# A change to a kernel

A Trainium2 kernel in raw Bass. Each change is traced through the code before it is run; then its result is given, and at the end why.

## The inputs

From the reference program:

~~~python
D_MODEL = 1024
BATCH = 1
SEQ = 1024
DEPTH = 1
GRID_W = 64
CTX_LEN = 256
HEAD_DIM = 64
A_HEADS = 8
A_KV_HEADS = 2
A_WINDOW = 128
A_BLOCK = 128
B_HEADS = 8
NA_MAX_KH = 8
NA_KW = 16
NA_ROW_BLOCK = 2
A_WIDTH = A_HEADS * HEAD_DIM
A_KV_WIDTH = A_KV_HEADS * HEAD_DIM
B_WIDTH = B_HEADS * HEAD_DIM
MIX_WIDTH = A_WIDTH + B_WIDTH
IN_COLS = A_WIDTH + 2 * A_KV_WIDTH + 3 * B_WIDTH
FFN_HIDDEN = -(-8 * D_MODEL // (3 * 256)) * 256
N_MOD = 6
ROPE_BASE = 10000.0
EPS = 1e-6
CHUNK = 64
N_MIXERS = 4
GLA_HEADS = 4
GLA_DK = (D_MODEL // 2) // GLA_HEADS
GLA_DV = D_MODEL // GLA_HEADS
GLA_GATE_RANK = 16
GLA_TAU = 16.0
GLA_IN = 2 * GLA_HEADS * GLA_DK + 2 * GLA_HEADS * GLA_DV + GLA_GATE_RANK
POOL_WINDOWS = (2, 4, 8, 16)
POOL_GROUPS = len(POOL_WINDOWS)
POOL_GW = D_MODEL // POOL_GROUPS
SSD_DINNER = 2 * D_MODEL
SSD_HEADDIM = 64
SSD_HEADS = SSD_DINNER // SSD_HEADDIM
SSD_GROUPS = 4
SSD_HPG = SSD_HEADS // SSD_GROUPS
SSD_STATE = 128
SSD_CONV = 4
SB_HEADS = 16
def setup_inputs(seed=0):
    out = dict(first_inputs(seed))
    for name, value in second_inputs(seed + 1).items():
        if name != "x":
            out[name + "_2"] = value
    return out
def setup_inputs(seed=0):
    import zlib
    import numpy as np
    out = dict(_drawn_inputs(seed))
    spreads = {}
    factors = {'norm1_g': 3.813,
     'qn_a': 8.0,
     'kn_a': 8.0,
     'sink_a': 8.0,
     'qn_b': 8.0,
     'kn_b': 8.0,
     'rpb_b': 8.0,
     'on_a': 3.027,
     'on_b': 3.03,
     'ffn_norm_w_2': 4.519,
     'final_norm_w_2': 2.851,
     'gla_norm_w_2': 5.305,
     'ffn_conv_b_2': 4.504}
    for name, (base, spread) in spreads.items():
        noise = np.random.default_rng([zlib.crc32(name.encode()), seed]).standard_normal(out[name].shape)
        drawn = base * np.exp(spread * noise) if base else spread * noise
        out[name] = __import__('jax').numpy.asarray(drawn.astype(out[name].dtype))
    for name, factor in factors.items():
        out[name] = (out[name] * factor).astype(out[name].dtype)
    return out
~~~

## The kernel

This version passes the check below. Parts that the changes do not touch are left out, as marked.

~~~python
from contextlib import ExitStack
import numpy as np
import concourse.bass as bass
from concourse import mybir
F = mybir.dt.float32
R = mybir.dt.float32r
BF = mybir.dt.bfloat16
ALU = mybir.AluOpType
ACT = mybir.ActivationFunctionType
AX = mybir.AxisListType.X
KB = 1024
BIG = 1.0e30
C_ID, C_ONE, C_BLK, C_PERM, C_SUF, C_DV, C_ML, C_MR = [128 * i for i in range(8)]
C_IND = 1024
C_EPS = 1026
C_N = 1032
V_BMOD, V_N1, V_QA, V_KA, V_QB, V_KB, V_ONA, V_ONB = 0, 48, 56, 57, 58, 59, 60, 64
V_N2, V_MIX, V_FFN, V_FIN, V_GLN, V_CW, V_CB = 68, 76, 84, 92, 100, 108, 240
V_N = 288
# ... lines 20 to 22 left out
LOG_EXP = "natural_log_exp_and_others"
NPAIR, NSLAB, NHID = 22, 44, 22
# ... lines 25 to 32 left out
KT = (4, 4, 3)
A0 = (0, 8, 16)
NU_ = 7 * len(KT)
# ... lines 36 to 45 left out
def down_at(u, i):
    return NP + 4 * u + i
# ... lines 48 to 55 left out
        self.sem, self.at, self.n = sem, {}, 0
    def mark(self, event):
        self.n += 1
        assert self.at.setdefault(event, self.n) == self.n, event
        return self.sem, 1
    def __call__(self, event):
        return self.sem, self.at[event]
class Landing:
    def __init__(self, sems, per=1):
        self.sems, self.per = sems, per
    def inc(self, n):
        return self.sems[n % len(self.sems)], 16
    def __call__(self, n):
        return self.sems[n % len(self.sems)], 16 * self.per * (n // len(self.sems) + 1)
class Slots:
    def __init__(self, n):
        self.n, self.i, self.of, self.back, self.held = n, 0, {}, [[] for _ in range(n)], None
    def take(self, e, name, *back):
        if self.i % self.n == self.held:
            self.i += 1
        j = self.i % self.n
        self.i += 1
        for signal, event in self.back[j]:
            e.wait_ge(*signal(event))
        self.of[name], self.back[j] = j, list(back)
        return j
class Counting:
    def take(self, *args, **kwargs):
        return self
# ... lines 85 to 126 left out
def halves_of(tag):
    return (1, 0) if tag in ("nm", "out") else (0, 1)
def res_event(res, m, final=True):
    return (res, 1) if final and m == 7 else res
def build(nc, T, out):
    o = 16512
    def at(name, off, shape, dt):
        return nc.alloc_sbuf_tensor_at(name, shape, dt, offset=off)
    cst = at("cst", o, [128, C_N], F); o += C_N * 4
    vec = at("vec", o, [128, V_N], F); o += V_N * 4
# ... lines 137 to 154 left out
    AH = o
    hh = at("hh", o, [128, 8, 1024], R); o += 32 * KB
    hl = at("hl", o, [128, 8, 1024], R); o += 32 * KB
    U = o
# ... lines 159 to 176 left out
    EPS = cst[:, C_EPS:C_EPS + 1]
    ONE = cst[:, C_ONE:C_ONE + 128]
# ... lines 179 to 216 left out
    xt = at("xt", U, [128, 8, 1024], F)
    x2 = at("x2", U + 32 * KB, [128, 1024], F)
    sqt = at("sqt", U + 36 * KB, [128, 2, 1024], F)
    rs2 = at("rs2", U + 32 * KB, [128, 1024], F)
    tt_ = at("tt_", U + 48 * KB, [128, 3, 1024], F)
    ph = [at(f"ph{z}", a, [128, 4, 512], R) for z, a in enumerate([AH + 16 * KB, V + 76 * KB, V + 92 * KB])]
    pl = [at(f"pl{z}", a + 8 * KB, [128, 4, 512], R) for z, a in enumerate([AH + 16 * KB, V + 76 * KB, V + 92 * KB])]
    xq_ = {c: at("xq" + c, a, [128, 4, 512], F) for c, a in
           (("11", V + 60 * KB), ("21", V + 68 * KB), ("12", AH), ("22", AH + 8 * KB), ("t1", V + 32 * KB))}
    wq_at = [[V + 56 * KB, V + 58 * KB, A_RAW + 8 * KB, A_RAW + 10 * KB], [A_RAW + 2 * KB * i for i in range(4)]]
# ... lines 227 to 232 stand in the diff
    gq = at("gq", U + 32 * KB, [128, 4, 1024], F)
    gd = at("gd", U + 48 * KB, [128, 8, 512], F)
    gst = at("gst", U + 64 * KB, [128, 8, 256], F)
    gt2 = at("gt2", U + 72 * KB, [128, 2, 1024], F)
    gsq = at("gsq", U + 80 * KB, [128, 2, 1024], F)
    gz = at("gz", U + 88 * KB, [128, 512], F)
    ge = at("ge", U + 90 * KB, [128, 512], F)
    glr = at("glr", U + 92 * KB, [32, 1024], F)
    wg2 = at("wg2", U + 96 * KB, [32, 512], F)
    grs = at("grs", U + 104 * KB, [128, 1024], F)
    go_ = at("go_", U + 88 * KB, [128, 2, 2, 1024], F)
    ub = at("ub", U, [128, 4, 1026], F)
    tg = at("tg", U + 4 * 4104, [128, 2, 1024], F)
    tv = at("tv", U + 4 * 4104 + 8 * KB, [128, 2, 1024], F)
    rs3 = at("rs3", U + 92 * KB, [128, 1024], F)
    def flat(x):
        return x.rearrange("p a b -> p (a b)")
    def by_column(x):
        return x.rearrange("p (c r) -> p r c", r=16)
    def by_row(x):
# ... lines 253 to 257 left out
    HALF = (slice(0, 512), slice(512, 1024))
    with ExitStack() as ctx:
        S = [ctx.enter_context(nc.psum_tensor(f"S{i}", [128, 1024], F)) for i in range(3)]
# ... lines 261 to 268 left out
        def landing(name, n, per=1):
            return Landing([sem(f"{name}{i}") for i in range(n)], per)
        l_const, l_crow, l_cs, l_cb, l_sink = (landing("l_" + n, 1, k) for n, k in
                                               (("const", 3), ("crow", 2), ("cs", 1), ("cb", 1), ("sink", 1)))
# ... lines 273 to 279 stand in the diff
        l_keep = landing("l_keep", 8)
        w_hi, w_lo = signal("w_hi"), signal("w_lo")
        made, summed, turned = signal("made"), signal("summed"), signal("turned")
        mod_made, l_turn = signal("mod_made"), landing("l_turn", 1, 8)
        scored, weighed, joined, swung = signal("scored"), signal("weighed"), signal("joined"), signal("swung")
        gated, held_g, kv_made, o_made = signal("gated"), signal("held_g"), signal("kv_made"), signal("o_made")
        a_set, a_sq, a_ln, a_rs, a_aff = (signal("a_" + n) for n in ("set", "sq", "ln", "rs", "aff"))
        a_vv, a_k, a_exp, a_pt, a_out, a_col = (signal("a_" + n) for n in ("vv", "k", "exp", "pt", "out", "col"))
        a_sink, a_osq, a_hh, a_act = (signal("a_" + n) for n in ("sink", "osq", "hh", "act"))
        a_gate, a_gd, a_v, a_q, a_o, a_gsq = (signal("a_" + n) for n in ("gate", "gd", "v", "q", "o", "gsq"))
        a_ub, a_tap, a_y = signal("a_ub"), signal("a_tap"), signal("a_y")
        d_mod, d_mv, d_xr, d_hh, d_hl, d_ev = (signal("d_" + n) for n in ("mod", "mv", "xr", "hh", "hl", "ev"))
        d_nrm, d_rp, d_set, d_ot, d_nm, d_pl = (signal("d_" + n) for n in ("nrm", "rp", "set", "ot", "nm", "pl"))
        d_rdn, d_mr, d_k, d_osc, d_res, d_y = (signal("d_" + n) for n in ("rdn", "mr", "k", "osc", "res", "y"))
        d_mul, d_dn, d_gz, d_gt, d_kd, d_st = (signal("d_" + n) for n in ("mul", "dn", "gz", "gt", "kd", "st"))
        d_gn, d_tap, d_fin = signal("d_gn"), signal("d_tap"), signal("d_fin")
# ... lines 296 to 298 left out
        p_out, p_osc, p_x2, p_gsq = (signal("p_" + n) for n in ("out", "osc", "x2", "gsq"))
        SL, ML = Slots(3), Slots(2)
# ... lines 301 to 329 left out
        def tile_done(tag, res, k, c=None):
            if tag not in ("nm", "out"):
                return d_res(res if c is None else (res, c))
            f = "f1" if tag == "nm" else "f2"
            return d_res((f, "x", k)) if k < 4 else d_dn((f, NU_ - 2 if c == 1 else NU_ - 1, k - 4))
# ... lines 335 to 372 left out
        def tensor_program(e):
            def step(w, name, kt, mm, k, j, hi, lo, jc=None, cx=None, each=None, parts=(0, 1, 2)):
                for n in parts:
# ... lines 376 to 378 left out
                    first, last = k == 0 and n == 0, k == kt - 1 and n == 2
# ... lines 380 to 611 left out
            def turn_out(k):
# ... lines 613 to 616 left out
                for half in range(2):
                    if k:
                        ML.take(e, ("turn", k, half), (a_hh, ("out", k, half)), (d_hl, ("out", k, half)))
                    dst = turned_out(k, half)
# ... lines 621 to 624 left out
            def sum_squares(tag):
                a = 0 if tag == "out" else 1
                j = SL.take(e, tag, (a_ln, (tag, halves_of(tag)[1])))
                e.wait_ge(*p_x2((tag, 6)))
                for r in HALF:
                    e.matmul(S[j][:, r], ONE, x2[:, r], start=True, stop=False)
                for c in halves_of(tag):
                    r = HALF[c]
                    e.wait_ge(*a_sq((tag, 7, c)))
                    e.matmul(S[j][:, r], ONE, sqt[:, a, r], start=False, stop=True).then_inc(*summed.mark((tag, c)))
# ... lines 635 to 648 left out
            def first_rows(f):
# ... lines 650 to 654 left out
                def row(s, k, xs=(0, 1, 2), hs=(0, 1)):
# ... lines 656 to 669 left out
                    if k % 4 == 3 and 2 in xs:
                        i.then_inc(*made.mark((f, n)))
# ... lines 672 to 682 left out
                for jm in range(2):
                    for signal_, event in ML.back[jm]:
                        e.wait_ge(*signal_(event))
# ... lines 686 to 692 stand in the diff
                    o, part = quarter(q, p), PART[p]
                    if t < NF + 6:
                        e.wait_ge(*row_free(f, t % 6 // 2))
# ... lines 696 to 709 left out
                    i.then_inc(*made.mark((f, t)))
# ... lines 711 to 722 left out
                for u, i in DOWN:
# ... lines 724 to 729 left out
                    elif p == 2 and g == 0:
                        e.wait_ge(*a_cp((f, "u2", i)))
                    else:
                        e.wait_ge(*d_dn((f, u - 1, i)))
                    e.wait_ge(*w_hi((f, n)))
                    e.wait_ge(*w_lo((f, n)))
                    for k in range(KT[g]):
# ... lines 737 to 739 left out
                        e.matmul(o, lo[:, k, :], ph[u % 3][:, k, :], start=False, stop=False, skip_group_check=not fresh)
                        if i == 0:
# ... lines 742 to 756 stand in the diff
                j = SL.take(e, ("turn", w), (d_kd, m) if kind == "gk" else (a_v, m))
                e.wait_ge(*d_gt(w))
# ... lines 759 to 762 left out
            gemm_pair((wl_, wv), (wl_, wv), *hi_lo("nm"), [[(d_gt, wl_)], [(d_gt, wv)]], mms=(16, 128), warm=18)
            jg = ML.take(e, "ends", (a_gd, "ends"))
            jd = SL.take(e, "decay", (d_gz, 7), (a_gd, 7))
            SL.held = jd
            Z, Dm = S[jd][:, 0:512], S[jd][:, 512:1024]
            def decay_z(i):
                if i == 0:
                    e.wait_ge(*d_gt(wl_))
                    e.wait_ge(*l_w2(0))
# ... lines 772 to 825 left out
            def head_sums(h):
# ... lines 827 to 829 left out
                e.matmul(S[j][:, 512:1024], cst[:, C_DV:C_DV + 128], gsq[:, 0, 512:1024], start=True, stop=True).then_inc(*summed.mark(("hs", h)))
# ... lines 831 to 852 left out
            for m in range(7):
                ready = (lambda k: a_hh(("go", k))) if m == 0 else None
                ready_lo = (lambda k: (p_hl if k % 2 else d_hl)(("go", k))) if m == 0 else None
# ... lines 856 to 863 stand in the diff
                    return
                n = 1024
                e.wait_ge(*l_raw(w))
                if w in (FIRST["gl"], FIRST["gl"] + 1):
                    e.wait_ge(*made(("f1", NB - 1)))
                elif w >= 2:
                    e.wait_ge(*made(w - 2))
                if w == FIRST["out"]:
                    e.wait_ge(*d_nm(NI - 1))
                e.activation(flat(wh[:, w % 2, :, :])[:, 0:n], raw[:, w % 3, 0:n], ACT.Copy).then_inc(*w_hi.mark(w))
# ... lines 874 to 877 left out
            e.activation(mrb[:, :], cst[:, C_MR:C_MR + 128], ACT.Copy).then_inc(*a_set.mark("masks"))
            for k in range(8):
# ... lines 880 to 883 left out
                if k >= 3:
                    e.wait_ge(*summed(("ms", k - 3)))
                e.activation(xq[:, k % 3, :], xw[:, k, :], ACT.Square).then_inc(*a_sq.mark(("ms", k)))
            j, jc = SL.of["ms"], ML.of["ms"]
            e.wait_ge(*summed(("ms", 7)))
# ... lines 889 to 894 left out
            for k in range(8):
# ... lines 896 to 898 left out
                e.activation(xk[:, 1024:1280], xk[:, 1024:1280], ACT.Identity,
                             bias=mv[:, M_CMOD + k:M_CMOD + k + 1]).then_inc(*a_aff.mark(("c", k)))
# ... lines 901 to 904 left out
            def unit_norm(u):
# ... lines 906 to 915 left out
                dst, w = unit_tile(u)
# ... lines 917 to 933 left out
                last = u
                if kind == "k":
                    last = ("c", u)
# ... lines 937 to 1032 left out
            def turn_out(k):
                g = vec[:, V_ONA + k:V_ONA + k + 1]
                for half in range(2):
                    e.wait_ge(*turned(("out", k, half)))
                    e.activation(token_order(hh[:, k, :], k, half), as_turned(k, half), ACT.Copy, scale=g).then_inc(*a_hh.mark(("out", k, half)))
            def square(tag, k, res):
                one = tag == "out"
                a = 0 if one else k % 2
                if k == 6:
                    e.preload_act_table_set(LOG_EXP)
                if k > 1 or (one and k > 0):
                    e.wait_ge(*p_x2((tag, k - (1 if one else 2))))
                if k == 7:
                    for c in halves_of(tag):
                        r = HALF[c]
                        e.wait_ge(*tile_done(tag, res, k, c))
                        e.activation(sqt[:, a, r], xt[:, k, r], ACT.Square).then_inc(*a_sq.mark((tag, 7, c)))
# ... lines 1050 to 1055 stand in the diff
                    r = HALF[c]
                    e.wait_ge(*summed((tag, c)))
                    e.activation(dst[:, r], S[j][:, r], ACT.Ln, bias=EPS).then_inc(*a_ln.mark((tag, c)))
                for c in halves_of(tag):
                    r = HALF[c]
# ... lines 1061 to 1067 stand in the diff
                    e.activation(hh[:, 0, r], tt_[:, TT[tag, 0], r], ACT.Copy).then_inc(*a_hh.mark((tag, 0) if c == halves_of(tag)[1] else (tag, 0, 0)))
                for k in range(1, 8):
                    e.wait_ge(*d_y((tag, k)))
                    e.activation(hh[:, k, :], tt_[:, TT[tag, k], :], ACT.Copy).then_inc(*a_hh.mark((tag, k)))
# ... lines 1072 to 1082 left out
            def block_hi(f, w0, n):
# ... lines 1084 to 1086 left out
                if n >= RING:
                    e.wait_ge(*made((f, n - RING)))
                elif n >= 2:
                    e.wait_ge(*made(w0 + (6 if n < 4 else 7)))
                x = block_src(f, n)
                e.activation(flat(wbh[wslot(f, n)][:, :, :])[:, 0:x.shape[1]], x, ACT.Copy).then_inc(*w_hi.mark((f, n)))
# ... lines 1093 to 1116 left out
            def gate(q, c):
# ... lines 1118 to 1120 left out
            def tap(q, s):
# ... lines 1122 to 1128 left out
                e.activation(buf[:, s, :], ub[:, 2 * (q % 2) + s, 2:1026], ACT.Identity, scale=vec[:, V_CW + 88 + n:V_CW + 89 + n],
                             bias=vec[:, V_CB + n:V_CB + n + 1]).then_inc(*a_tap.mark(("f2", q, s)))
# ... lines 1131 to 1159 left out
            def part_x_hi(f, u, c):
                g, p = u // 7, DOWN_ORDER[u % 7]
                k0, k1 = chunks(u)[c]
                e.wait_ge(*made((f, AT[NPAIR - 1, (5, 2, 6)[u]] if u < 3 else down_at(u - 3, 3))))
                if p in (1, 2, 3):
                    e.wait_ge(*l_hl(part_index(f, g, {1: 0, 2: 1, 3: 3}[p])))
                else:
                    e.wait_ge(*d_t((f, "sum", g, p, c)))
                e.activation(ph[u % 3][:, k0:k1, :], part_raw(u)[:, k0:k1, :], ACT.Copy).then_inc(*a_th.mark((f, "x", u, c)))
            def ffn(f, w0, tag, shift, out_tag):
# ... lines 1170 to 1207 left out
                if f == "f2":
                    tap(0, 0)
                    tap(0, 1)
                    e.wait_ge(*made((f, FIRST_BLOCKS.index((3, 1)))))
                    for h in range(2):
                        e.activation(ub[:, 3, 2 + 512 * h:514 + 512 * h], M[h][:, :], ACT.Copy).then_inc(*a_ub.mark((f, 3, h)))
# ... lines 1214 to 1224 left out
                for t in range(NF + (4 if f == "f2" else 0), NP):
                    after(f, w0, t)
# ... lines 1227 to 1232 stand in the diff
                    n = down_at(u, i)
                    if u == 0:
# ... lines 1235 to 1248 stand in the diff
            split_hi(FIRST["gl"] + 1)
            normed("nm")
            def turn_kv(w):
                kind, m = PLAN[w]
                if kind == "gv":
                    e.wait_ge(*turned(w))
                    if m == 0:
                        e.wait_ge(*l_spill(0))
                    e.activation(vo[:, m // 2, :, 128 * (m % 2):128 * (m % 2) + 128],
                                 S[SL.of["turn", w]][:, :].rearrange("p (a b) -> p a b", b=128), ACT.Copy).then_inc(*a_v.mark(m))
            jd, jg = SL.of["decay"], ML.of["ends"]
            Z, Dm = S[jd][:, 0:512], S[jd][:, 512:1024]
            def decay(i):
# ... lines 1262 to 1264 left out
                e.activation(ge[:, :], ge[:, :], ACT.Exp, scale=-1.0).then_inc(*a_gate.mark(("exp", i)))
                e.wait_ge(*a_gate(("exp", i)))
                e.activation(ge[:, :], ge[:, :], ACT.Ln, bias=1.0).then_inc(*a_gate.mark(("ln", i)))
                e.wait_ge(*held_g(("d", i)))
                e.activation(gd[:, i, :], Dm, ACT.Exp).then_inc(*a_gd.mark(i))
# ... lines 1270 to 1322 left out
            for m in range(4):
# ... lines 1324 to 1326 left out
                e.wait_ge(*made(w))
                e.activation(gq[:, m, :], S[SL.of[w]][:, :], ACT.Copy, scale=float(128 ** -0.5)).then_inc(*a_q.mark(m))
            def form(k):
# ... lines 1330 to 1332 left out
                e.activation(hh[:, k, :], vo_part(k), ACT.Copy).then_inc(*a_hh.mark(("go", k)))
            for m in range(8):
# ... lines 1335 to 1340 left out
                e.wait_ge(*made(w))
# ... lines 1342 to 1346 left out
            w0 = FIRST["go"]
            split_hi(w0 + 2)
# ... lines 1349 to 1355 stand in the diff
            e.tensor_scalar(mv[:, M_QB:M_QB + 1], vec[:, V_QB:V_QB + 1], -0.125, None, ALU.mult)
            e.tensor_scalar(mv[:, M_KB:M_KB + 1], vec[:, V_KB:V_KB + 1], -1.0, None, ALU.mult).then_inc(*d_mv.mark("qg"))
            last = None
            for n in range(16 - NPM):
# ... lines 1360 to 1362 left out
                for i in range(2):
                    c = (M_RAW, M_CMOD)[i] + NPM + n
                    if last is not None:
                        e.wait_ge(*d_mod(last))
                    last = (n, i)
                    e.tensor_tensor_reduce(mjk[:, :], mtl[:, n, :], crow[:, i, :], 1.0, 0.0, ALU.mult, ALU.add,
                                           mv[:, c:c + 1]).then_inc(*d_mod.mark(last))
            mp = M[ML.of["mod"]][:, 0:2 * NPM].rearrange("p (m c) -> p c m", c=2)
            e.wait_ge(*d_mod(last))
# ... lines 1372 to 1375 left out
            e.tensor_tensor(mv[:, M_CMOD:M_CMOD + NPM], mp[:, 1, :], vec[:, V_BMOD:V_BMOD + NPM], ALU.add).then_inc(*d_mv.mark("cmod"))
            e.wait_ge(*d_mv("cmod"))
            e.scalar_tensor_tensor(mv[:, M_G1:M_G1 + 8], mv[:, M_MOD + 8:M_MOD + 16], 1.0, vec[:, V_N1:V_N1 + 8],
                                   ALU.add, ALU.mult).then_inc(*d_mv.mark("g1"))
# ... lines 1380 to 1397 left out
                e.tensor_tensor(hcl[:, k, :], xk[:, 1024:1280], hch[:, k, :].bitcast(F), ALU.subtract).then_inc(*d_hl.mark(("inc", k)))
# ... lines 1399 to 1417 left out
            def unit_norm(u):
# ... lines 1419 to 1421 left out
                dst, w = unit_tile(u)
# ... lines 1423 to 1485 left out
            for i in range(NI + 4):
                if i >= 4:
                    take_out(i - 4)
                if i < NI:
                    n, kind, h, p, b, k0, L = ITEMS[i]
                    c, w, D = b + 8 * (n % 4), 256 + L, S[i % 2]
                    nm = nmx[:, c:c + 1]
# ... lines 1493 to 1678 left out
                    e.tensor_tensor(pr[:, s, r], pr[:, s, r], sg[:, s, r], ALU.mult).then_inc(*d_mul.mark(("f1", q, c)))
# ... lines 1680 to 1691 left out
                    e.tensor_tensor(tv[:, s, :], tv[:, s, :], tg[:, s, :], ALU.mult).then_inc(*d_mul.mark(("f2", q, s)))
# ... lines 1693 to 1700 left out
            def first_sums_f2():
# ... lines 1702 to 1731 left out
                quarter_sum("f2", AT[4, 2])
                weight_sums("f2", 5, (6,))
# ... lines 1734 to 1740 stand in the diff
                    if gate is not None:
                        i = e.scalar_tensor_tensor(x, src, gate[:, m:m + 1], x, ALU.mult, ALU.add)
                    else:
                        i = e.tensor_tensor(x, src, x, ALU.add)
                    i.then_inc(*done)
                def evict(u, i):
# ... lines 1747 to 1749 left out
                    e.wait_ge(*made((f, down_at(u, i))))
                    o, done = down_bank(u, i), d_dn.mark((f, u, i))
                    if p in (1, 6):
                        e.wait_ge(*(a_cp((f, "u2", i)) if (p, g) == (6, 0) else d_dn((f, u - (4 if p == 6 else 3), i))))
                        e.tensor_tensor(u2[:, i, :], o, u2[:, i, :], ALU.add).then_inc(*done)
                    elif p == 2:
                        if g == 0:
                            e.wait_ge(*l_xt((8 if f == "f1" else 24) + i))
                        else:
                            e.wait_ge(*d_dn((f, u - 7, i)))
                        add(i, 0, o, done)
                    elif p == 5:
                        if g == 0:
                            e.wait_ge(*l_xt((8 if f == "f1" else 24) + 4 + i))
                        else:
                            e.wait_ge(*d_dn((f, u - 4, i)))
                        add(i + 4, 1, o, done)
                    elif p == 3:
                        if g > 0:
                            e.wait_ge(*d_dn((f, u - 7, i)))
                        add(i, 1, o, done)
                    elif p == 7:
                        e.wait_ge(*(d_res(("u2", f, i, 1)) if g == last else d_dn((f, u - 3, i))))
                        add(i + 4, 1, o, done)
                    else:
                        if g > 0:
# ... lines 1776 to 1788 stand in the diff
                    if p == 5:
                        for c in (2, 3):
                            e.wait_ge(*l_wq(quarter_index(f, g, c)))
                        e.wait_ge(*(w_lo((f, down_at(7 * g - 5, i))) if g else made((f, NP - 1))))
                        i_ = e.tensor_tensor(s1, a21, a22, ALU.add)
                    elif p == 7:
                        e.wait_ge(*l_wq(quarter_index(f, g, 0)))
                        e.wait_ge(*d_s((f, g, 5, i)))
                        i_ = e.tensor_tensor(a21, a11, a21, ALU.subtract)
                    elif p == 6:
                        e.wait_ge(*d_s((f, g, 7, i)))
                        e.wait_ge(*w_lo((f, down_at(7 * g, i))))
                        i_ = e.tensor_tensor(a11, s1, a11, ALU.subtract)
                    else:
                        e.wait_ge(*d_s((f, g, 6, i)))
                        e.wait_ge(*w_lo((f, down_at(7 * g + 1, i))))
                        i_ = e.tensor_tensor(a12, a12, a11, ALU.subtract)
                    i_.then_inc(*d_s.mark((f, g, p, i)))
                def part_sum(g, p, c):
                    k0, k1 = chunks(7 * g)[c]
                    b11, b12, b21, b22, t1 = (xq_[y][:, k0:k1, :] for y in ("11", "12", "21", "22", "t1"))
                    if p == 5:
                        e.wait_ge(*l_hl(part_index(f, g, 0)))
                        e.wait_ge(*l_hl(part_index(f, g, 2)))
                        if g > 0:
                            e.wait_ge(*d_tl((f, "x", 7 * g - 5, c)))
                        i_ = e.tensor_tensor(t1, b12, b11, ALU.subtract)
                    elif p == 7:
                        e.wait_ge(*l_hl(part_index(f, g, 3)))
                        e.wait_ge(*d_t((f, "sum", g, 5, c)))
                        i_ = e.tensor_tensor(b12, b22, b12, ALU.subtract)
                    elif p == 6:
                        e.wait_ge(*p_tl((f, "x", 7 * g, c)))
                        e.wait_ge(*d_t((f, "sum", g, 7, c)))
                        i_ = e.tensor_tensor(b11, b12, b11, ALU.add)
                    else:
                        e.wait_ge(*d_tl((f, "x", 7 * g + 1, c)))
                        e.wait_ge(*d_t((f, "sum", g, 6, c)))
                        i_ = e.tensor_tensor(b21, b21, b11, ALU.subtract)
                    i_.then_inc(*d_t.mark((f, "sum", g, p, c)))
                def part_x_lo(u, c):
                    k0, k1 = chunks(u)[c]
# ... lines 1831 to 1861 stand in the diff
                e.wait_ge(*d_t((f, "t4", 3)))
                if f == "f2":
                    for s in range(4):
                        i = e.memset(ub[:, s, 0:2], 0.0)
                    i.then_inc(*d_set.mark("ub"))
                third_lo(f, "t1")
                weight_sums(f, 2, (5, 7))
                if f == "f1":
                    e.wait_ge(*made((f, FIRST_BLOCKS.index((2, 1)))))
                    e.wait_ge(*a_act((f, 0)))
                    e.tensor_tensor(pr[:, 0, :], S[2][:, :], sg[:, 0, :], ALU.mult).then_inc(*d_mul.mark((f, 1, 0)))
                weight_sums(f, 2, (6,))
                third_lo(f, "t2")
                third_lo(f, "t3")
                if f == "f1":
                    e.wait_ge(*made((f, FIRST_BLOCKS.index((3, 1)))))
                    e.wait_ge(*a_act((f, 1)))
                    for h, r in enumerate(HALF):
                        e.tensor_tensor(pr[:, 1, r], M[h][:, :], sg[:, 1, r], ALU.mult).then_inc(*d_mul.mark((f, 1, 1, h)))
                third_lo(f, "t4")
                weight_sums(f, 2, (3,))
                if f == "f2":
                    first_sums_f2()
                for t in range(NF + (14 if f == "f2" else 0), NP):
                    if f == "f1" or t > AT[4, 7]:
                        (after_f1 if f == "f1" else after_f2)(t)
                    if t + RING + 1 < NP:
                        q, p = PROD[t + RING + 1]
                        if q >= 3 and not (f == "f2" and q == 5 and p in (1, 6)):
                            weight_sums(f, q, {1: (5, 7), 6: (6,), 3: (3,)}.get(p, ()))
# ... lines 1892 to 1898 stand in the diff
            e.memset(glr[:, :], 1.0).then_inc(*d_set.mark("glr"))
            e.wait_ge(*made(wl_))
# ... lines 1901 to 1903 left out
            def turn_kv(w):
                kind, m = PLAN[w]
                if kind == "gk":
# ... lines 1907 to 1909 left out
                    e.tensor_tensor(d, S[SL.of["turn", w]][:, :].rearrange("p (a b) -> p a b", b=128), d, ALU.mult).then_inc(*d_kd.mark(m))
            for n in range(12):
# ... lines 1912 to 1918 left out
                e.wait_ge(*made(w))
# ... lines 1920 to 1938 left out
            def head_norm(h):
                e.wait_ge(*a_rs(("hs", h)))
                for d in range(2):
                    g = vec[:, V_GLN + 2 * h + d:V_GLN + 2 * h + d + 1]
                    e.scalar_tensor_tensor(vo_part(2 * h + d), go_[:, h % 2, d, :], g, grs[:, :],
                                           ALU.mult, ALU.mult).then_inc(*d_gn.mark(2 * h + d))
# ... lines 1945 to 1954 left out
            for m in range(8):
# ... lines 1956 to 1963 left out
                e.tensor_tensor(vo_part(m), vo_part(m), gt2[:, m % 2, :], ALU.mult).then_inc(*d_mul.mark(("gr", m)))
            w0 = FIRST["go"]
            for m in range(8):
# ... lines 1967 to 1979 stand in the diff
                    return
                n = 1024
# ... lines 1982 to 1986 left out
            def unit_rope(u):
# ... lines 1988 to 1994 left out
                e.tensor_tensor(x, x, cs[:, 0, :], ALU.mult).then_inc(*p_rope.mark(("c", u)))
# ... lines 1996 to 2045 left out
            for i in range(NI + 5):
                if i >= 5:
                    n, kind, h, p, b, k0, L = ITEMS[i - 5]
                    if b % 4 == 3:
                        c = 8 * (n % 4) + b - 3
                        dst = (oa if kind == "a" else ob)[:, b - 3:b + 1, 64 * h:64 * h + 64]
# ... lines 2052 to 2073 left out
            def square(tag, k):
                a = 0 if tag == "out" else k % 2
                if k == 7:
                    return
                e.wait_ge(*a_sq((tag, k)))
                if k == 0:
                    e.tensor_copy(x2[:, :], sqt[:, a, :]).then_inc(*p_x2.mark((tag, k)))
                else:
                    e.wait_ge(*p_x2((tag, k - 1)))
                    e.tensor_tensor(x2[:, :], x2[:, :], sqt[:, a, :], ALU.add).then_inc(*p_x2.mark((tag, k)))
# ... lines 2084 to 2113 left out
            def part_x_lo(f, u, c):
                k0, k1 = chunks(u)[c]
                e.wait_ge(*a_th((f, "x", u, c)))
                e.tensor_tensor(pl[u % 3][:, k0:k1, :], part_raw(u)[:, k0:k1, :], ph[u % 3][:, k0:k1, :].bitcast(F),
                                ALU.subtract).then_inc(*p_tl.mark((f, "x", u, c)))
            def ffn(f, dn, tag):
                for k in range(8):
                    part_lo(f, k)
                    if k in (1, 2):
                        block_lo(f, 3 + k)
                for n in range(6, 14):
                    block_lo(f, n)
                for t in range(NF, NP):
                    if t < NP - 2:
                        block_lo(f, t + RING)
                    if t == NP - 4:
                        part_x_lo(f, 0, 0)
                        part_x_lo(f, 0, 1)
                block_lo(f, NP + 4)
# ... lines 2133 to 2142 stand in the diff
            split_lo(FIRST["gl"] + 1)
            normed("nm")
            wl_, wv = FIRST["gl"], FIRST["gv"]
# ... lines 2146 to 2178 left out
        def sync_program(e):
# ... lines 2180 to 2292 left out
            def load_quarter(f, g, c):
                half = c // 2
                a = A0[g] + (KT[g] if c % 2 else 0)
                if g == 0:
                    e.wait_ge(*made((f, AT[NPAIR - 1, 7 if half else 1])))
                else:
                    u = 7 * g - 7
                    if c == 3:
                        for z in range(2):
                            e.wait_ge(*p_tl((f, "x", u + 3, z)))
                            e.wait_ge(*d_t((f, "sum", g - 1, 7, z)))
                    else:
                        for z in range(2):
                            e.wait_ge(*d_tl((f, "x", u + {0: 4, 1: 6, 2: 5}[c], z)))
                            if c == 0:
                                e.wait_ge(*d_t((f, "sum", g - 1, 4, z)))
                for z in range(2):
                    e.wait_ge(*l_hid((a + KT[g] - 2 + z) + (NHID if f == "f2" else 0)))
                dst = xq_[("11", "21", "12", "22")[c]][:, 0:KT[g], :]
                src = T["hid" + f[1]][a:a + KT[g], :, HALF[half]].rearrange("a p c -> p a c")
                e.dma_start(dst, src).then_inc(*l_hl.inc(part_index(f, g, c)))
# ... lines 2314 to 2324 left out
            def load_x(f, k):
                last = NPAIR - 1
# ... lines 2327 to 2356 left out
            def ffn(f):
                last = NPAIR - 1
# ... lines 2359 to 2375 left out
                load_quarter(f, 0, 3)
                load_weights(f, 0, 2)
                load_weights(f, 0, 3)
                if f == "f2":
                    load_x(f, 2)
                    store_hidden(f, last, (0,))
                    load_x(f, 3)
                    load_x(f, 4)
                    store_hidden(f, last, (1,))
                else:
                    store_hidden(f, last)
                    load_x(f, 4)
# ... lines 2388 to 2401 stand in the diff
                load_slab(FIRST["gl"] + n, w_lo(("f1", down_at(NU_ - 3, 3))))
            for k in range(8):
                e.wait_ge(*tile_done("nm", None, k))
                e.dma_start(T["spill"][k], xt[:, k, :]).then_inc(*l_spill.inc(0))
            e.dma_start(wg2[0:17, :], T["w_gate2"]).then_inc(*l_w2.inc(0))
            for w in range(FIRST["gl"], FIRST["go"] + 2):
                refill(w)
            e.wait_ge(*l_spill(0))
            for k in range(8):
                e.wait_ge(*(p_hl if k % 2 else d_hl)(("go", k)))
# ... lines 2412 to 2420 stand in the diff
        for program in (tensor_program, scalar_program, vector_program, gpsimd_program, sync_program):
            program(Counting())
        for s in signals:
            s.at, s.n = dict(s.at), 0
        SL, ML = Slots(3), Slots(2)
# ... lines 2426 to 2482 left out
def layout(i):
# ... lines 2484 to 2522 left out
    bias = np.where(ok[None], i["rpb_b"][0][:, dr, dc], f(-BIG)).astype(f)
# ... lines 2524 to 2552 left out
~~~

## The check

Each version is built for the chip and then run in the instruction-level simulator with its race detector on. The run must end, and the outputs must be finite and agree with the reference within bounds. A version can fail by a data race, a semaphore race, a deadlock, NaN or inf, wrong values, a read of memory that it has not written, or a refusal by the build. The simulator fills memory that was never written with NaN and refuses most reads of bytes that still belong to an earlier tile.

## Change 1, to the kernel above

~~~diff
--- before.py
+++ after.py
@@ -227,6 +227,7 @@
     wq_at += [[AH + a * KB + 2 * KB * i for i in range(4)] for a in (32, 40, 48)]
     wq = [[at(f"wq{c}{i}", a, [128, 512], F) for i, a in enumerate(x)] for c, x in enumerate(wq_at)]
     u2 = at("u2", AH + 56 * KB, [128, 4, 512], F)
+    sqd = at("sqd", AH + 16 * KB, [128, 4, 1024], F)
     sg = at("sg", U + 16 * KB, [128, 2, 1024], F)
     pr = at("pr", U + 24 * KB, [128, 2, 1024], F)
     vo = at("vo", U, [128, 4, 8, 256], F)
@@ -273,7 +274,7 @@
         l_x, l_raw, l_mod, l_mr, l_bias = (landing("l_" + n, k) for n, k in
                                            (("x", 8), ("raw", 3), ("mod", 4), ("mr", 3), ("bias", 2)))
         s_head = [sem("l_head0"), sem("l_head1")]
-        l_xt, l_spill, l_w2, l_out = landing("l_xt", 8), landing("l_spill", 1, 8), landing("l_w2", 1), landing("l_out", 1, 8)
+        l_xt, l_spill, l_w2, l_out = landing("l_xt", 8), landing("l_spill", 1, 8), landing("l_w2", 1), landing("l_out", 1, 16)
         l_rf, l_hid, l_hl = landing("l_rf", 4), landing("l_hid", 2), landing("l_hl", 8)
         def l_wq(n):
             return l_x.sems[n % 4], 16 + 64 * (n // 4 + 1)
@@ -686,7 +687,7 @@
                     ML.back[jm] = [(a_ub, (f, 3, jm))] if f == "f2" else [(d_mul, (f, 1, 1, jm))]
                 for k in range(8):
                     row(3, k)
-            def ffn(f, dn):
+            def ffn(f, tag):
                 first_rows(f)
                 for t in range(NF, NP):
                     q, p = PROD[t]
@@ -742,15 +743,26 @@
                             e.wait_ge(*part_lo_done(f, u, k // 2))
                         i_ = e.matmul(o, hi[:, k, :], pl[u % 3][:, k, :], start=False, stop=k == KT[g] - 1, skip_group_check=not fresh)
                     i_.then_inc(*made.mark((f, n)))
-                u = NU_ - 3
-                SL.back = [[(d_dn, (f, u, 0)), (d_dn, (f, u, 1))], [(d_dn, (f, u, 2)), (d_dn, (f, u, 3))],
-                           [(d_dn, (f, NU_ - 1, 0)), (d_dn, (f, NU_ - 1, 1))]]
-                ML.back = [[(d_dn, (f, NU_ - 1, 2))], [(d_dn, (f, NU_ - 1, 3))]]
-                SL.i = 0
+                    if u == NU_ - 1 and i == 0:
+                        SL.back = [[(d_dn, (f, u - 2, 0)), (d_dn, (f, u - 2, 1))], [(d_dn, (f, u - 2, 2)), (d_dn, (f, u - 2, 3))],
+                                   [(d_dn, (f, u, 0)), (d_dn, (f, u, 1))]]
+                        ML.back = [[(d_dn, (f, u, 2))], [(d_dn, (f, u, 3))]]
+                        SL.i = 0
+                        SL.take(e, tag, (a_ln, (tag, 0)))
+                        e.wait_ge(*p_x2((tag, 3)))
+                        for r in HALF:
+                            e.matmul(S[0][:, r], ONE, x2[:, r], start=True, stop=False)
+                    if u == NU_ - 1 and i == 1:
+                        square_sums(tag, 1)
+            def square_sums(tag, c):
+                for m in range(4, 8):
+                    e.wait_ge(*a_sq((tag, m, c)))
+                    i = e.matmul(S[0][:, HALF[c]], ONE, sqd[:, m - 4, HALF[c]], start=False, stop=m == 7)
+                i.then_inc(*summed.mark((tag, c)))
             def hi_lo(tag):
                 return (lambda k: a_hh((tag, k))), (lambda k: p_hl((tag, k)) if k % 2 else d_hl((tag, k)))
-            ffn("f1", "d1")
-            sum_squares("nm")
+            ffn("f1", "nm")
+            square_sums("nm", 0)
             def turn_kv(w):
                 kind, m = PLAN[w]
                 n = w - FIRST["gv"]
@@ -856,8 +868,8 @@
                 gemm(w0 + m, w0 + m, ready, ready_lo, [(d_res, ("go", m))])
             gemm_by_half(w0 + 7, w0 + 7, [(d_res, res_event(("go", 7), 7))])
             sum_squares("nf")
-            ffn("f2", "d2")
-            sum_squares("out")
+            ffn("f2", "out")
+            square_sums("out", 0)
         def scalar_program(e):
             def split_hi(w):
                 if w >= len(PLAN):
@@ -1050,6 +1062,16 @@
                     return
                 e.wait_ge(*tile_done(tag, res, k))
                 e.activation(sqt[:, a, :], xt[:, k, :], ACT.Square).then_inc(*a_sq.mark((tag, k)))
+            def square_half(tag, m, c):
+                r = HALF[c]
+                e.wait_ge(*tile_done(tag, None, m, c))
+                e.activation(sqd[:, m - 4, r], xt[:, m, r], ACT.Square).then_inc(*a_sq.mark((tag, m, c)))
+            def rstd_half(tag, dst, c):
+                r = HALF[c]
+                e.wait_ge(*summed((tag, c)))
+                e.activation(dst[:, r], S[0][:, r], ACT.Ln, bias=EPS).then_inc(*a_ln.mark((tag, c)))
+                e.wait_ge(*a_ln((tag, c)))
+                e.activation(dst[:, r], dst[:, r], ACT.Exp, scale=-0.5).then_inc(*a_rs.mark((tag, c)))
             def rstd(tag, dst):
                 j = SL.of[tag]
                 for c in halves_of(tag):
@@ -1061,7 +1083,7 @@
                     e.wait_ge(*a_ln((tag, c)))
                     e.activation(dst[:, r], dst[:, r], ACT.Exp, scale=-0.5).then_inc(*a_rs.mark((tag, c)))
             def normed(tag):
-                rstd(tag, rs2)
+                rstd_half(tag, rs2, 0)
                 for c in halves_of(tag):
                     r = HALF[c]
                     e.wait_ge(*d_y((tag, 0, c)))
@@ -1227,6 +1249,8 @@
                     if t == NP - 4:
                         part_x_hi(f, 0, 0)
                         part_x_hi(f, 0, 1)
+                part_x_hi(f, 1, 0)
+                part_x_hi(f, 1, 1)
                 block_hi(f, w0, NP + 4)
                 block_hi(f, w0, NP + 5)
                 for u, i in DOWN:
@@ -1235,14 +1259,25 @@
                         e.wait_ge(*made((f, n)))
                         e.activation(u2[:, i, :], down_bank(u, i), ACT.Copy).then_inc(*a_cp.mark((f, "u2", i)))
                     block_hi(f, w0, n + RING)
-                    if u + 1 < NU_ and i < 2:
-                        part_x_hi(f, u + 1, i)
-                    if u >= NU_ - 2:
-                        m = i + 4 * (u - NU_ + 2)
-                        square(out_tag, m, None)
-                        if out_tag == "out" and m < 7:
-                            e.wait_ge(*a_sq((out_tag, m)))
-                            e.activation(xt[:, m, :], xt[:, m, :], ACT.Copy, scale=vec[:, V_FIN + m:V_FIN + m + 1]).then_inc(*a_y.mark((out_tag, m)))
+                    if u + 2 < NU_ and i < 2:
+                        part_x_hi(f, u + 2, i)
+                    if u == NU_ - 3 and i > 0:
+                        square_whole(out_tag, i - 1)
+                    elif u == NU_ - 2:
+                        if i == 0:
+                            square_whole(out_tag, 3)
+                            e.preload_act_table_set(LOG_EXP)
+                            e.wait_ge(*made((f, down_at(NU_ - 3, 3))))
+                        square_half(out_tag, i + 4, 1)
+                    elif u == NU_ - 1:
+                        square_half(out_tag, i + 4, 0)
+                        if i == 1:
+                            rstd_half(out_tag, rs2 if out_tag == "nm" else rs3, 1)
+            def square_whole(tag, m):
+                square(tag, m, None)
+                if tag == "out":
+                    e.wait_ge(*a_sq((tag, m)))
+                    e.activation(xt[:, m, :], xt[:, m, :], ACT.Copy, scale=vec[:, V_FIN + m:V_FIN + m + 1]).then_inc(*a_y.mark((tag, m)))
             ending("f1", w0, "n2", "out")
             ffn("f1", w0, "n2", mv[:, M_MOD + 24:M_MOD + 32], "nm")
             split_hi(FIRST["gl"])
@@ -1349,7 +1384,7 @@
             split_hi(w0 + 3)
             ending("f2", w0, "nf", "go")
             ffn("f2", w0, "nf", None, "out")
-            rstd("out", rs3)
+            rstd_half("out", rs3, 0)
         def vector_program(e):
             e.wait_ge(*l_const(0))
             e.tensor_scalar(mv[:, M_QA:M_QA + 1], vec[:, V_QA:V_QA + 1], -0.125, None, ALU.mult)
@@ -1734,7 +1769,7 @@
                 taps(3, 1)
                 e.wait_ge(*d_tap(("f2", 2, 1, 1)))
                 quarter_sum("f2", AT[4, 7])
-            def down(f, gate):
+            def down(f, gate, out_half):
                 last = len(KT) - 1
                 def add(m, h, src, done):
                     x = xt[:, m, HALF[h]]
@@ -1776,13 +1811,16 @@
                             e.wait_ge(*(d_res(("u2", f, i, 2)) if g == last else d_dn((f, u - 7, i))))
                         add(i + 4, 0, o, done)
                 def rest_u2(u, i):
-                    e.wait_ge(*d_dn((f, u, i)))
-                    e.wait_ge(*d_dn((f, u - 1, i)))
-                    add(i, 1, u2[:, i, :], d_res.mark((f, "x", i)))
-                    e.wait_ge(*d_dn((f, u - 2, i)))
-                    add(i + 4, 1, u2[:, i, :], d_res.mark(("u2", f, i, 1)))
-                    e.wait_ge(*d_dn((f, u - 5, i)))
-                    add(i + 4, 0, u2[:, i, :], d_res.mark(("u2", f, i, 2)))
+                    if u == NU_ - 3:
+                        e.wait_ge(*d_dn((f, u, i)))
+                        e.wait_ge(*d_dn((f, u - 1, i)))
+                        add(i, 1, u2[:, i, :], d_res.mark((f, "x", i)))
+                    elif u == NU_ - 2:
+                        e.wait_ge(*d_dn((f, u - 1, i)))
+                        e.wait_ge(*d_dn((f, u - 3, i)))
+                        add(i + 4, 1, u2[:, i, :], d_res.mark(("u2", f, i, 1)))
+                        e.wait_ge(*d_dn((f, u - 6, i)))
+                        add(i + 4, 0, u2[:, i, :], d_res.mark(("u2", f, i, 2)))
                 def weight_sum(g, p, i):
                     w = slice(0, 128 * KT[g])
                     a11, a12, a21, a22, s1 = (wq[c][i][:, w] for c in range(5))
@@ -1831,31 +1869,52 @@
                     e.wait_ge(*a_th((f, "x", u, c)))
                     e.tensor_tensor(pl[u % 3][:, k0:k1, :], part_raw(u)[:, k0:k1, :], ph[u % 3][:, k0:k1, :].bitcast(F),
                                     ALU.subtract).then_inc(*d_tl.mark((f, "x", u, c)))
+                for c in range(2):
+                    part_x_lo(1, c)
+                for p in (5, 7, 6):
+                    for c in range(2):
+                        part_sum(0, p, c)
                 for u, i in DOWN:
                     s, g = u % 7, u // 7
+                    if u == NU_ - 2:
+                        rest_u2(u, i)
                     evict(u, i)
-                    if g == last and s == 4:
+                    if u == NU_ - 3:
                         rest_u2(u, i)
                     if s == 0:
                         if g == 0:
                             weight_sum(g, 5, i)
+                        else:
+                            weight_sum(g, 7, i)
+                    elif s == 1:
+                        if g == 0:
                             weight_sum(g, 7, i)
                         weight_sum(g, 6, i)
-                    elif s == 1:
                         weight_sum(g, 3, i)
                     elif s == 6 and g < last:
                         weight_sum(g + 1, 5, i)
-                        weight_sum(g + 1, 7, i)
-                    if i in (1, 2) and u + 1 < NU_ and (s + 1) % 7 not in (0, 3):
-                        part_x_lo(u + 1, i - 1)
-                    if s == 0 and g == 0 and i > 1:
-                        part_sum(g, 5, i - 2)
-                    elif s == 1 and i < 2:
-                        part_sum(g, 7, i)
-                    elif s == 2:
-                        part_sum(g, 6 if i < 2 else 4, i % 2)
-                    elif s == 6 and g < last and i % 2:
-                        part_sum(g + 1, 5, i // 2)
+                    if i in (1, 2) and u + 2 < NU_ and (u + 2) % 7 not in (0, 3):
+                        part_x_lo(u + 2, i - 1)
+                    if s == 2 and i > 1:
+                        part_sum(g, 4, i - 2)
+                    elif g < last:
+                        if (s, i) in ((4, 3), (5, 0)):
+                            part_sum(g + 1, 5, 0 if i else 1)
+                        elif s == 5 and i > 1:
+                            part_sum(g + 1, 7, i - 2)
+                        elif s == 6 and i in (0, 3):
+                            part_sum(g + 1, 6, i // 3)
+                    if out_half is not None and u == NU_ - 1 and i == 2:
+                        out_half(1)
+            def out_half(c):
+                r = HALF[c]
+                e.wait_ge(*a_rs(("out", c)))
+                for k in range(8):
+                    if k < 4:
+                        i = e.tensor_tensor(xt[:, k, r], xt[:, k, r], rs3[:, r], ALU.mult)
+                    else:
+                        i = e.scalar_tensor_tensor(xt[:, k, r], xt[:, k, r], vec[:, V_FIN + k:V_FIN + k + 1], rs3[:, r], ALU.mult, ALU.mult)
+                    i.then_inc(*d_fin.mark((k, c)))
             def ffn(f, dn, tag, gain, gate):
                 part_sums(f, tag, gain, f == "f1")
                 e.wait_ge(*p_tl((f, "b22", 3)))
@@ -1892,7 +1951,7 @@
                     if f == "f2" and t == NP - 1:
                         taps(NPAIR - 1, 0)
                         taps(NPAIR - 1, 1)
-                down(f, gate)
+                down(f, gate, out_half if f == "f2" else None)
             ffn("f1", "d1", "n2", mv[:, M_G2:M_G2 + 8], mv[:, M_MOD + 40:M_MOD + 48])
             normed("nm", vec[:, V_MIX:V_MIX + 8])
             wl_, wv = FIRST["gl"], FIRST["gv"]
@@ -1967,13 +2026,7 @@
                 e.wait_ge(*l_xt(16 + m))
                 residual(m, w0 + m, ("go", m), None, m == 7)
             ffn("f2", "d2", "nf", vec[:, V_FFN:V_FFN + 8], None)
-            for c in halves_of("out"):
-                r = HALF[c]
-                e.wait_ge(*a_rs(("out", c)))
-                i = e.scalar_tensor_tensor(xt[:, 7, r], xt[:, 7, r], vec[:, V_FIN + 7:V_FIN + 8], rs3[:, r], ALU.mult, ALU.mult)
-            i.then_inc(*d_fin.mark(7))
-            for k in range(7):
-                e.tensor_tensor(xt[:, k, :], xt[:, k, :], rs3[:, :], ALU.mult).then_inc(*d_fin.mark(k))
+            out_half(0)
         def gpsimd_program(e):
             def split_lo(w):
                 if w >= len(PLAN):
@@ -2133,10 +2186,12 @@
                 block_lo(f, NP + 5)
                 for u, i in DOWN:
                     block_lo(f, down_at(u, i) + RING)
-                    if i in (1, 2) and u + 1 < NU_ and (u + 1) % 7 in (0, 3):
-                        part_x_lo(f, u + 1, i - 1)
-                    if u >= NU_ - 2:
-                        square(tag, i + 4 * (u - NU_ + 2))
+                    if i in (1, 2) and u + 2 < NU_ and (u + 2) % 7 in (0, 3):
+                        part_x_lo(f, u + 2, i - 1)
+                    if u == NU_ - 3 and i > 0:
+                        square(tag, i - 1)
+                    elif u == NU_ - 2 and i == 0:
+                        square(tag, 3)
             ending("f1", w0, "n2")
             ffn("f1", "d1", "nm")
             split_lo(FIRST["gl"])
@@ -2388,14 +2443,14 @@
                 for k in (5, 6, 7):
                     load_x(f, k)
                 for g in range(1, len(KT)):
+                    load_quarter(f, g, 3)
                     load_weights(f, g, 1)
-                    load_quarter(f, g, 3)
+                    load_quarter(f, g, 0)
                     load_weights(f, g, 0)
-                    load_quarter(f, g, 0)
+                    load_quarter(f, g, 2)
                     load_weights(f, g, 2)
-                    load_quarter(f, g, 2)
+                    load_quarter(f, g, 1)
                     load_weights(f, g, 3)
-                    load_quarter(f, g, 1)
             ending("f1", FIRST["out"], "out")
             ffn("f1")
             for n in range(3):
@@ -2412,9 +2467,10 @@
                 e.dma_start(xt[:, k, :], T["spill"][k]).then_inc(*l_xt.inc(16 + k))
             ending("f2", FIRST["go"], "go")
             ffn("f2")
-            for k in (7, 0, 1, 2, 3, 4, 5, 6):
-                e.wait_ge(*d_fin(k))
-                e.dma_start(out[k], xt[:, k, :]).then_inc(*l_out.inc(0))
+            for c in (1, 0):
+                for k in range(8):
+                    e.wait_ge(*d_fin((k, c)))
+                    e.dma_start(out[k][:, HALF[c]], xt[:, k, HALF[c]]).then_inc(*l_out.inc(0))
             e.wait_ge(*l_out(0))
         for s in signals:
             s.at = Expected()
~~~

### Trace

1. Hunks in order.
- `sqd` at `AH + 16 * KB`, 16 KiB.
- `l_out` per 8 → 16.
- Tensor `ffn` takes `tag`; at `(NU_-1, 0)` it claims S[0] and sums `x2`; at `(NU_-1, 1)` it runs `square_sums(tag, 1)`; half 0 follows `ffn`.
- Scalar: `square_half`, `rstd_half`; `part_x_hi` runs two units ahead; squares start at `NU_-3`; half 1 of `rs2`/`rs3` is made at `(NU_-1, 1)`.
- Vector: `rest_u2` split over two units; weight sums and part sums moved; `part_x_lo` two ahead; `out_half`.
- GpSimd: `part_x_lo` two ahead; `x2` gets tiles 0–3 only.
- Sync: load order of g ≥ 1 changed; the output stored as 16 half tiles.

2. Constants. `KT = (4, 4, 3)`, so `NU_` = 21, and u = 18, 19, 20 are the last units. The waits in `load_quarter` and `part_sum` give the order of p over s = 0..6 as 1, 2, 5, 3, 6, 7, 4. Part buffers are `ph[u % 3]`: u = 18 uses ph0, u = 19 ph1, u = 20 ph2.

3. Does `sqd` hit live data? It covers AH+16..32 KiB, which is ph0 (16..24), pl0 (24..32) and `hh` rows 4–7. The last reader of ph0/pl0 is u = 18. At (19, 0) the scalar engine does `e.wait_ge(*made((f, down_at(NU_ - 3, 3))))` before the first `square_half`, so those reads are over. `hh` rows 4–7 are written in `normed` only after `rstd_half(tag, rs2, 0)` waited on `summed((tag, 0))`, and the half-1 call waited on `summed((tag, 1))`. Nothing collides here.

4. Is the sum of squares complete? Tiles 0, 1, 2 are squared at (18, 1..3) and tile 3 at (19, 0); `x2` reaches `p_x2((tag, 3))`. Tiles 4–7 add to S[0] from `sqd`. `x2` opens both banks with `start=True`, and each half ends with `stop=m == 7`. Half 1 of tiles 4–7 is final at `d_dn(19, i)` and half 0 at `d_dn(20, i)`, as `tile_done` says. Half 1 is squared at u = 19 and half 0 at u = 20. `SL.take` at (20, 0) waits on `d_dn(18, 0)` and `d_dn(18, 1)` for S[0]. The values are right.

5. The split of `rest_u2`. At u = 18 `add(i, 1, ...)` runs after `d_dn(18, i)` and `d_dn(17, i)`. At u = 19, before `evict`, the two other adds wait on `d_dn(18)`, `d_dn(16)` and `d_dn(13)`, the same producers as the removed lines had. `evict` of p = 7 waits on `d_res(("u2", f, i, 1))`, now marked just ahead of it on the same queue. This closes without a cycle.

6. Look-ahead by two. `part_x_hi(u + 2)` waits on `made(down_at(u - 1, 3))`, the last reader of that slot. For u + 2 = 20 it needs `d_t((f, "sum", 2, 4, c))`, made at (16, 2) and (16, 3). Vector lo parts: 20 % 7 = 6 is on Vector at (18, 1..2). Upfront, `part_sum(0, 5)`, `(0, 7)` and `(0, 6)` need the four quarters and `p_tl(x, 0)`, which GpSimd makes at `t == NP - 4`. All have a producer ahead of them.

7. Where do `rs2` and `rs3` lie now that half 1 is written early? `rs2` is at U+32 KiB, on top of `x2`. Its half-1 write waits on `summed((tag, 1))`, whose matmul follows both `x2` matmuls; the Trainium skill's TensorEngine page says matmuls start and complete in program order, so `x2` is read out by then.

8. `rs3` is `at("rs3", U + 92 * KB, [128, 1024], F)`, so half 1 is bytes U+94..96 KiB. ph2 is at `V + 92 * KB`, 8 KiB, with rows of 2 KiB: k = 0 at V+92, k = 1 at V+94, k = 2 at V+96. Question: is V near U? The line defining V is left out, so the printed buffers must bound it. `t1` at V+32 KiB lives during the down phase beside `xt` at U..U+32 KiB, and V+56..108 KiB holds two of the wq tiles, the quarters 11 and 21, ph1, pl1, ph2 and pl2; none of these may lie on `xt`, which puts V at U or above.

9. The upper bound: 16512 + 4128 + 1152 + 65536 = 87328 bytes for the start, `cst`, `vec`, `hh` and `hl`. `raw` (three slabs of 1024 floats, 12 KiB) and the hi and lo slab pairs (two of [8, 128] words, 8 KiB each) serve the GLA gemms while `vo` and the g-buffers fill U almost to U+108 KiB, so 28672 bytes more lie outside: 116000. The Trainium skill's SBUF page gives 224 KiB = 229376 bytes per partition, leaving 113376. V + 108 KiB = V + 110592 must fit, so V − U is at most 2784 bytes even with nothing for `mv` and the rest. The sizes of the lo pair rest on its symmetry with `wh`. Then ph2 begins between U+92 and about U+94.7 KiB, and U+94..96 meets its row k = 1 or k = 0. `KT[2]` = 3, so both rows are read.

10. Who reads ph2 then? u = 20, 20 % 3 = 2: every i of u = 20 multiplies `ph[u % 3][:, k, :]`, i = 0..3. The scalar program at (20, 1) runs `square_half(out_tag, 5, 0)`, then `rstd_half(out_tag, rs3, 1)` for `"out"`. Its waits are `d_dn((f2, 20, 1))` through `tile_done` and `summed(("out", 1))`, marked on the tensor queue right after (20, 1). The tensor queue then goes on to (20, 2) and (20, 3), both reading ph2.

11. Is there any other wait that holds the `Ln` into `rs3[:, 512:1024]` until `made(20, 3)`? `block_hi(f, w0, n + RING)` at (20, 1) concerns blocks past the last down block, so it can supply no wait on (20, 3), and the scalar queue has only reached (20, 1). The removed `rstd("out", rs3)` ran after `sum_squares("out")`, whose matmuls stood behind all of u = 20; that ordering left with it. In f1 the buffer is `rs2`, over x2 and t1, whose last unit is 16, so f1 escapes.

12. Remaining places. Output: 16 DMAs with `per` 16 give 256 on `l_out`, as waited. `out_half(1)` at (20, 2) waits on `a_rs(("out", 1))`, which needs only `summed` after (20, 1): no cycle. Tiles 0–3 were scaled by `V_FIN` on Scalar and 4–7 take it in `out_half`. The moved `weight_sum` calls keep the `d_s` chain 5, 7, 6, 4. Quarter loads go 3, 0, 2, 1, in the order in which u+3, u+4, u+5, u+6 free the buffers.

13. Weighing. The one fault found is the ScalarEngine's write of `rs3` half 1 over part of ph2 while the matmuls of (20, 2) and (20, 3) in f2 still read it, with no wait between. It would also spoil the last products, but the unordered accesses come first. The remaining doubt is the unseen line for V. The forecast is a data race in SBUF.

Verdict before the run: it fails with a data race (chance of passing: 12 in 100).

### Result

The version read memory that it had not written, or went out of bounds.

~~~text
RuntimeError: Attempt to read data for sbuf tensor ph2_159 (id: 116) accessed memory that's potentially conflicting with
  - rs3_207 (line 134, 
~~~

## Trying a fix

Steps 8 to 11 found it: `ph2_159` is the buffer read, `rs3_207` (line 134; the message is cut there) the tensor on its bytes. The repair needs a home clear of ph2: `rs2`'s bytes at U + 32 KB, which f1 already uses for its early half.

~~~diff
--- before.py
+++ after.py
@@ -246,5 +246,5 @@
     tg = at("tg", U + 4 * 4104, [128, 2, 1024], F)
     tv = at("tv", U + 4 * 4104 + 8 * KB, [128, 2, 1024], F)
-    rs3 = at("rs3", U + 92 * KB, [128, 1024], F)
+    rs3 = at("rs3", U + 32 * KB, [128, 1024], F)
     def flat(x):
         return x.rearrange("p a b -> p (a b)")
~~~

`rs3` now covers only `x2` and likely the old `t1`. The `Ln` of half 1 waits on `summed(("out", 1))`, behind both `x2` matmuls, and `t1` is last split for u = 16. No space is added. What could remain is an unseen use of `rs3` or of U + 32 KB, or a later fault hidden in the output order. The same layout in f1 makes a pass likely. Chance of passing: 83 in 100.

The patched version passed the check.

The pass confirms that `rs3` at `U + 32 * KB` clears the refused read (not run on a chip). The patch cures the fault and adds no wait; the early half 1 and the half-tile stores stay. One word of the try is false: the "only" in "covers only `x2`". `gq` and `rs2` lie at `U + 32 * KB` too, and `tv` ends 32 bytes past it. Other uses in left-out lines were, as the forecast said, unseen.

## Why change 1 failed

The deciding rule is the refusal of bytes owned by another tile, from the check's statement and the message. Before the change, `rstd("out", rs3)` waited on sums queued behind all of u = 20, so no product was left to read the shared bytes. A chip could give wrong values too: no wait holds `Ln` back, and the Trainium skill's architecture page calls unsynchronised access to one memory a real hazard.

The trace in hindsight. Steps 8 to 11 reached the true pair and the missing wait. Step 13 went wrong: "the unordered accesses come first". It assumed, without checking, that the race detector speaks before the ownership check.

The section on the check says the simulator "refuses most reads of bytes that still belong to an earlier tile". Steps 10 and 11 describe a write under one name, then a read under another. That left a refused read possible beside a reported race.

Recounted, the sums of step 9 hold: 87328 + 28672 = 116000, and 229376 − 116000 − 110592 = 2784. Its 8 KiB for the lo pair remains an inference, as it said. That all 28672 bytes lie clear of the bytes up to V + 108 KiB, and not only of U's buffers, is an inference too, which step 9 did not say; the message confirms the overlap it was used for. The trace named no second fault, and the patched version showed none.

Two slips decided nothing. Step 6 says that the upfront part sums need the four quarters, but `part_sum(0, 5)`, `(0, 7)` and `(0, 6)` wait on quarters 0, 2 and 3 only. Step 12 gives the `d_s` chain as 5, 7, 6, 4, but the last call is `weight_sum(g, 3, i)`, so the chain is 5, 7, 6, 3.

To carry over. When a result buffer is written earlier than before, list every buffer whose bytes it shares and find what orders the write after that buffer's last use. If an aliased name is read after the write, expect this simulator to be able to refuse the read rather than report a race.
